# A change to a kernel

A Trainium2 kernel in Tile. Each change is traced through the code before it is run; then its result is given, and at the end why.

## The inputs

From the reference program:

~~~python
D_MODEL = 1024
BATCH = 1
SEQ = 1024
DEPTH = 2
GRID_W = 64
CTX_LEN = 256
N_HEADS_A = 4
DH_A = 64
DV_A = 2 * DH_A
WIDTH_A = N_HEADS_A * DV_A
N_HEADS_B = 4
DK_B = 64
DV_B = 64
WIDTH_BK = N_HEADS_B * DK_B
WIDTH_B = N_HEADS_B * DV_B
FN_GROUPS = 4
FN_GROUP_DIM = 64
WIDTH_C = FN_GROUPS * FN_GROUP_DIM
MIX_WIDTH = WIDTH_A + WIDTH_B + WIDTH_C
PROJ_SIZES = (WIDTH_A, WIDTH_A, WIDTH_A, WIDTH_BK, WIDTH_BK, WIDTH_BK, WIDTH_B, WIDTH_B, WIDTH_C)
PROJ_WIDTH = 3 * WIDTH_A + 3 * WIDTH_BK + 2 * WIDTH_B + WIDTH_C
D_FF = 2816
CONV_W = 3
Q_BLOCK = 128
CHUNK = 64
ROPE_BASE = 10000.0
EPS = 1e-6
kernel_name = 'hybrid_diffattn_hgrn2_fnet_convffn_dit'
_drawn_inputs = setup_inputs
def setup_inputs(seed: int = 0) -> dict:
    key = jax.random.key(seed)
    ks = jax.random.split(key, 20)
    f32 = jnp.float32
    def nrm(k, shape, s):
        return s * jax.random.normal(k, shape, f32)
    return {
        'x': nrm(ks[0], (BATCH, SEQ, D_MODEL), 1.0),
        'c': nrm(ks[1], (BATCH, D_MODEL), 1.0),
        'ctx': nrm(ks[2], (BATCH, CTX_LEN, D_MODEL), 1.0),
        'c_ctx': nrm(ks[3], (D_MODEL,), 1.0),
        'w_ada': nrm(ks[4], (DEPTH, D_MODEL, 6 * D_MODEL), 0.5 * D_MODEL ** -0.5),
        'b_ada': nrm(ks[5], (DEPTH, 6 * D_MODEL), 0.02),
        'norm1_w': 1.0 + nrm(ks[6], (DEPTH, D_MODEL), 0.05),
        'norm2_w': 1.0 + nrm(ks[7], (DEPTH, D_MODEL), 0.05),
        'w_in': nrm(ks[8], (DEPTH, D_MODEL, PROJ_WIDTH), D_MODEL ** -0.5),
        'lam_qk': nrm(ks[9], (DEPTH, 4, DH_A), 0.1),
        'subln_w': 1.0 + nrm(ks[10], (DEPTH, DV_A), 0.05),
        'lb_param': nrm(ks[11], (DEPTH, 2, WIDTH_BK), 0.5),
        'hgrn_norm_w': 1.0 + nrm(ks[12], (DEPTH, DV_B), 0.05),
        'w_fnet': nrm(ks[13], (DEPTH, WIDTH_C, WIDTH_C), WIDTH_C ** -0.5),
        'w_out': nrm(ks[14], (DEPTH, MIX_WIDTH, D_MODEL), MIX_WIDTH ** -0.5),
        'w_up': nrm(ks[15], (DEPTH, D_MODEL, 2 * D_FF), D_MODEL ** -0.5),
        'conv_w': jnp.array([0.0, 1.0, 0.0], f32)[None, :, None] + nrm(ks[16], (DEPTH, CONV_W, 2 * D_FF), 0.2),
        'conv_b': nrm(ks[17], (DEPTH, 2 * D_FF), 0.02),
        'w_down': nrm(ks[18], (DEPTH, D_FF, D_MODEL), D_FF ** -0.5),
        'final_norm_w': 1.0 + nrm(ks[19], (D_MODEL,), 0.05),
    }
def setup_inputs(seed=0):
    import zlib
    import numpy as np
    out = dict(_drawn_inputs(seed))
    spreads = {}
    factors = {'norm1_w': 2.907,
     'lam_qk': 8.0,
     'subln_w': 4.249,
     'hgrn_norm_w': 8.0,
     'conv_b': 6.539,
     'norm2_w': 4.65}
    for name, (base, spread) in spreads.items():
        noise = np.random.default_rng([zlib.crc32(name.encode()), seed]).standard_normal(out[name].shape)
        drawn = base * np.exp(spread * noise) if base else spread * noise
        out[name] = __import__('jax').numpy.asarray(drawn.astype(out[name].dtype))
    for name, factor in factors.items():
        out[name] = (out[name] * factor).astype(out[name].dtype)
    return out
~~~

## The kernel

This version passes the check below. Parts that the changes do not touch are left out, as marked.

~~~python
import math
from contextlib import ExitStack
import concourse.bass as bass
import concourse.tile as tile
from concourse import mybir
from concourse._compat import with_exitstack
F32 = mybir.dt.float32
F32R = mybir.dt.float32r
AF = mybir.ActivationFunctionType
ALU = mybir.AluOpType
AX = mybir.AxisListType
PSUM = bass.MemoryType.PSUM
P = 128
D = 1024
KD = D // P
CTX = 256
LAT = 1024
T = CTX + LAT
DEPTH = 2
NH = 4
DH = 64
CH = 64
NLEV = 7
SG = 256
EB, AHEAD, PC = 2, 1, 1
DFF = 2816
NF = DFF // P
EPS = 1e-6
LAT_CH = [(256, 512), (768, 512)]
CTX_CH = [(0, 256)]
SM = {}
_n = 0
for _l in range(DEPTH):
    for _name, _w in (("b_ada", 48), ("n1", 8), ("n2", 8), ("cw", 132), ("cb", 44), ("sub", 1), ("hg", 1), ("lb", 4)):
        SM[_name, _l] = _n
        _n += _w
SM["fin"] = _n
SM["c"] = _n + 8
NSM = _n + 24
CST = {}
# ... lines 41 to 44 left out
NCST = _n
ROPE_ORDER = [*range(0, 16), *range(32, 48), *range(16, 32), *range(48, 64)]
W_TILES = [*range(8), *range(12, 18), *range(20, 24)]
WT = {n: i for i, n in enumerate(W_TILES)}
def segs(chunks):
    return [(t0 + a, SG) for t0, n in chunks for a in range(0, n, SG)]
def cap(t, off, *dims):
    a = t[:, :] if len(t.shape) == 2 else t
    return bass.AP(a.tensor, a.offset + off, [list(a.ap[0])] + [list(d) for d in dims])
@with_exitstack
def backbone(ctx: ExitStack, tc: tile.TileContext, xt, cvec, wada, wada0, win, winv, wout, wup, wdown, wfn,
             small, lam4, cst, rope, dft, chm, out, dbg=None):
    nc = tc.nc
    V, S, G, PE, DMA = nc.vector, nc.scalar, nc.gpsimd, nc.tensor, nc.sync
    cp = ctx.enter_context(tc.tile_pool(name="const", bufs=1))
    wp = ctx.enter_context(tc.tile_pool(name="w", bufs=3))
    dp = ctx.enter_context(tc.tile_pool(name="dram", bufs=1, space=bass.MemoryType.DRAM))
    cs = cp.tile([P, NCST], F32, name="cs")
    sm = cp.tile([P, NSM], F32, name="sm")
    DMA.dma_start(out=sm, in_=small)
    DMA.dma_start(out=cs, in_=cst)
    def C(name):
        o, w = CST[name]
        return cs[:, o:o + w]
    ident, ones, bdiag = C("id"), C("ones"), C("bd")
    eps_t = cp.tile([P, 1], F32, name="eps_t")
    V.memset(eps_t, EPS)
    one_t = cp.tile([P, 1], F32, name="one_t")
    V.memset(one_t, 1.0)
    vd = [dp.tile([3, T, 256], F32, name=f"vd{l}") for l in range(DEPTH)]
    pj = [dp.tile([NH, 2, P, T], F32, name=f"pj{l}") for l in range(DEPTH)]
    ud = [dp.tile([2, P, T], F32, name=f"ud{l}") for l in range(DEPTH)]
    mgd = [dp.tile([8, P, T], F32, name=f"mgd{l}") for l in range(DEPTH)]
    xsd = dp.tile([KD, P, T], F32, name="xsd")
    csd = dp.tile([2, D], F32, name="csd")
    mod = [[cp.tile([P, 48], F32, name=f"mod{l}_{s}") for s in range(2)] for l in range(DEPTH)]
    scl = [[cp.tile([P, 16], F32, name=f"scl{l}_{s}") for s in range(2)] for l in range(DEPTH)]
    nlam = cp.tile([P, DEPTH], F32, name="nlam")
    subw = cp.tile([P, DEPTH], F32, name="subw")
    lbt = cp.tile([P, 3, 4], F32, name="lbt")
    def mark(label):
        if dbg is not None:
            dbg(label)
    def modcol(l, s, part, k):
        return mod[l][s][:, part * 8 + k: part * 8 + k + 1]
    def load_w(src, n=1024):
        raw = wp.tile([P, 1024], F32, tag="wr", bufs=2, name="wr")
        DMA.dma_start(out=raw[:, :n], in_=src)
        hi = wp.tile([P, 1024], F32R, tag="wh", name="wh")
        S.copy(out=hi[:, :n], in_=raw[:, :n])
        lo = wp.tile([P, 1024], F32R, tag="wl", bufs=2, name="wl")
        G.tensor_tensor(out=lo[:, :n], in0=raw[:, :n], in1=hi[:, :n], op=ALU.subtract)
        return hi, lo
    def terms3(kw):
        first, second = [], []
        for w, c, h in kw:
            first += [(w[0][:, c:c + P], h[0]), (w[0][:, c:c + P], h[1])]
            second.append((w[1][:, c:c + P], h[0]))
        return first + second
    def ada_tiles(pool, l, s, tiles, cb, eng_of, bufs=2):
        for n in tiles:
            raw = pool.tile([P, D], F32, tag="adaw", bufs=bufs, name="adaw")
            DMA.dma_start(out=raw, in_=wada[l, n])
            for si in s:
                acc = mod[l][si][:, n:n + 1]
                junk = pool.tile([P, D], F32, tag="adaj", bufs=1, name="adaj")
                if eng_of() is V:
                    V.scalar_tensor_tensor(out=junk, in0=raw, scalar=1.0, in1=cb[si], op0=ALU.mult, op1=ALU.mult, accum_out=acc)
                else:
                    G.tensor_tensor(out=junk, in0=raw, in1=cb[si], op=ALU.mult)
                    S.activation(out=junk, in_=junk, func=AF.Copy, accum_out=acc)
    def ada_start(pool, psp):
        row = pool.tile([2, D], F32, tag="crow", bufs=1, name="crow")
        DMA.dma_start(out=row, in_=cvec)
        S.activation(out=row, in_=row, func=AF.Silu)
        DMA.dma_start(out=csd, in_=row)
        ct = pool.tile([P, KD, 2], F32, tag="ct", bufs=1, name="ct")
        silu = S.activation(out=ct, in_=sm[:, SM["c"]:SM["c"] + 16].rearrange("p (k s) -> p k s", s=2), func=AF.Silu)
        with tc.issue_after(silu.ins):
            S.preload_act_table_set("natural_log_exp_and_others")
        for i in range(12):
            n0 = (i // 2) * 2 + (i % 2) * 8 if i < 8 else 2 * i
            w = pool.tile([P, KD, 256], F32, tag="adaw", bufs=3, name="adaw")
            DMA.dma_start(out=w, in_=wada0[i])
            ps = psp.tile([P, 2, 2], F32, tag="ada", bufs=2, name="adap")
            for j in range(2):
                for k in range(KD):
                    PE.matmul(ps[:, j, :], lhsT=w[:, k, j * P:(j + 1) * P], rhs=ct[:, k, :], start=(k == 0), stop=(k == KD - 1))
            o = SM["b_ada", 0] + n0
            for s in range(2):
                V.tensor_tensor(out=mod[0][s][:, n0:n0 + 2], in0=ps[:, :, s], in1=sm[:, o:o + 2], op=ALU.add)
                if i < 8 and i % 2:
                    mod_scale(0, s, 0, n0 - 8, n0 - 6)
    def load_c(pool, n):
        cb = []
        for s in range(n):
            t = pool.tile([P, D], F32, tag=f"cb{s}", bufs=1, name="cb")
            DMA.dma_start(out=t, in_=csd[s].partition_broadcast(P))
            cb.append(t)
        return cb
    def mod_bias(l, s, n0, n1):
        o = SM["b_ada", l]
        V.tensor_tensor(out=mod[l][s][:, n0:n1], in0=mod[l][s][:, n0:n1], in1=sm[:, o + n0:o + n1], op=ALU.add)
    def mod_scale(l, s, which, k0=0, k1=KD):
        o = SM["n1" if which == 0 else "n2", l]
        part = 1 if which == 0 else 4
        V.scalar_tensor_tensor(out=scl[l][s][:, which * 8 + k0:which * 8 + k1], in0=mod[l][s][:, part * 8 + k0:part * 8 + k1],
                               scalar=1.0, in1=sm[:, o + k0:o + k1], op0=ALU.add, op1=ALU.mult)
    def ranges(with_ctx):
        return [(256, 1024, 0)] + ([(0, 256, 1)] if with_ctx else [])
    class Rstd:
        def __init__(self, with_ctx, acc, tmp):
            self.lo = 0 if with_ctx else CTX
            self.with_ctx, self.acc, self.tmp, self.n = with_ctx, acc, tmp, 0
        def add(self, x, chunks=None):
            r = slice(self.lo, T)
            if self.n == 0:
                S.activation(out=self.acc[:, r], in_=x[:, r], func=AF.Square)
            else:
                sq = self.tmp()
                S.activation(out=sq[:, r], in_=x[:, r], func=AF.Square)
                V.tensor_tensor(out=self.acc[:, r], in0=self.acc[:, r], in1=sq[:, r], op=ALU.add)
            self.n += 1
        def finish(self, psp, tags=("gl", "gc"), nbuf=(3, 2)):
            acc = self.acc
            pl = psp.tile([P, 1024], F32, tag=tags[0], bufs=nbuf[0], name="ssl")
            for i, (t0, n) in enumerate(LAT_CH):
                PE.matmul(pl[:, i * 512:i * 512 + n], lhsT=ones, rhs=acc[:, t0:t0 + n], start=True, stop=True)
            if self.with_ctx:
                pc = psp.tile([P, 256], F32, tag=tags[1], bufs=nbuf[1], name="ssc")
                PE.matmul(pc, lhsT=ones, rhs=acc[:, 0:256], start=True, stop=True)
            for t0, n, s in ranges(self.with_ctx):
                S.activation(out=acc[:, t0:t0 + n], in_=(pl if s == 0 else pc), func=AF.Ln, scale=1.0 / D, bias=eps_t)
                S.activation(out=acc[:, t0:t0 + n], in_=acc[:, t0:t0 + n], func=AF.Exp, scale=-0.5)
            return acc
    def modulated(xs, rs, l, which, with_ctx, tmp, hp):
        lo = 0 if with_ctx else CTX
        hs = []
        for k in range(KD):
            t = tmp()
            hh = hp.tile([P, T], F32R, tag=f"hh{k}", name="hh")
            hl = hp.tile([P, T], F32R, tag=f"hl{k}", name="hl")
# ... lines 187 to 201 left out
    def mixers(l, hs, hpool, xsrc, ada):
        last = l == DEPTH - 1
# ... lines 204 to 206 left out
        epool = tc.tile_pool(name=f"stage{l}", bufs=2, side="right")
        ep = epool.__enter__()
        with tc.tile_pool(name=f"psg{l}", bufs=3, space=PSUM) as psg:
            def gemm(nt, chunks, evac):
                w = load_w(win[l, nt])
                for t0, n in chunks:
                    ps = psg.tile([P, 512], F32, tag="g", name="g")
                    for i, (a, b) in enumerate(terms3([(w, k * P, hs[k]) for k in range(KD)])):
                        PE.matmul(ps[:, :n], lhsT=a, rhs=b[:, t0:t0 + n], start=(i == 0), stop=(i == 3 * KD - 1))
                    evac(ps[:, :n], t0, n)
            def gemm_v(j):
# ... lines 218 to 224 left out
                for i in range(T // P):
                    ps = psg.tile([P, 512], F32, tag="g", name="gv")
                    for m, (_, a, b) in enumerate(terms):
                        PE.matmul(ps[:, :256], lhsT=a[:, i * P:(i + 1) * P], rhs=b, start=(m == 0), stop=(m == len(terms) - 1))
                    st = ep.tile([P, 512], F32, tag="st", name="st")
                    S.copy(out=st[:, :256], in_=ps[:, :256])
                    DMA.dma_start(out=vd[l][j, i * P:(i + 1) * P, :], in_=st[:, :256])
            def spill(dst):
                def f(ps, t0, n):
                    st = ep.tile([P, 512], F32, tag="st", name="st")
                    S.copy(out=st[:, :n], in_=ps)
                    DMA.dma_start(out=dst[:, t0:t0 + n], in_=st[:, :n])
                return f
            def head(h):
                gemm(4 + h, both, spill(pj[l][h, 0]))
                gemm(h, qch, spill(pj[l][h, 1]))
            with tc.tile_pool(name=f"psx{l}", bufs=5, space=PSUM) as psx:
                with tc.tile_pool(name=f"hgrn{l}", bufs=1, side="right") as gp:
# ... lines 243 to 254 left out
                zpools = [tc.tile_pool(name=f"za{l}", bufs=1, side="right")]
                zps = [zpools[0].__enter__()]
                rpool = tc.tile_pool(name=f"rope{l}", bufs=2, side="right")
                rpp = rpool.__enter__()
                zls = {}
                def ztiles(i):
                    zl = zps[i].tile([P, 2, T], F32R, tag="zl", name="zl")
                    V.memset(zl[64:128, 0, :].bitcast(F32), 0.0)
                    V.memset(zl[0:64, 1, :].bitcast(F32), 0.0)
                    zls[i] = zl
                rows = (slice(0, 64), slice(64, 128))
                def late(h):
                    zk = zps[h % 2].tile([P, 2, T], F32R, tag="zk", name="zk")
                    zq = zps[h % 2].tile([P, 2, T], F32R, tag="zq", name="zq")
                    zl = zls[h % 2]
                    for isq in range(2):
                        for t0, n in (qch if isq else CTX_CH + LAT_CH):
                            cs_ = slice(t0, t0 + n)
                            raw = rpp.tile([P, 512], F32, tag="raw", bufs=1, name="raw")
                            DMA.dma_start(out=raw[:, :n], in_=pj[l][h, isq, :, cs_])
                            if t0 >= CTX:
                                rp = rpp.tile([P, 2, 512], F32, tag="rp", bufs=1, name="rp")
                                DMA.dma_start(out=rp, in_=rope[:, :, t0 - CTX:t0 - CTX + n])
                                rot = rpp.tile([P, 512], F32, tag="rot", bufs=1, name="rot")
# ... lines 279 to 283 left out
                            hi = rpp.tile([P, 512], F32R, tag="hi", bufs=1, name="hi")
                            lw = rpp.tile([P, 512], F32R, tag="lw", bufs=1, name="lw")
                            scale = DH ** -0.5 if isq else 1.0
                            S.activation(out=hi[:, :n], in_=raw[:, :n], func=AF.Copy, scale=scale)
                            V.scalar_tensor_tensor(out=lw[:, :n], in0=raw[:, :n], scalar=scale, in1=hi[:, :n], op0=ALU.mult, op1=ALU.subtract)
                            for c in range(2):
                                r, ro = rows[c], rows[1 - c]
                                to = [(zq, r, hi), (zq, ro, hi), (zl, r, lw)] if isq else [(zk, r, hi), (zk, ro, lw)]
                                for z, rr, part in to:
                                    DMA.dma_start(out=z[rr, c, cs_].bitcast(F32), in_=part[r, :n].bitcast(F32))
                    return zk, zq, zl
                mark("fnet")
                with tc.tile_pool(name=f"fnet{l}", bufs=1, side="right") as fp:
                    fnet(l, fp, psx, not last)
                    mark("fill2")
                    ztiles(0)
                    zs = [late(0)]
                    head(3)
                    gemm_v(1)
                hpool.__exit__(None, None, None)
        zpools.append(tc.tile_pool(name=f"zb{l}", bufs=1, side="right"))
        zps.append(zpools[1].__enter__())
        ztiles(1)
        MA = (4, 5, 6)
        with tc.tile_pool(name=f"mga{l}", bufs=len(MA), side="left") as mga:
            with tc.tile_pool(name=f"att{l}", bufs=2, side="left") as ap, tc.tile_pool(name=f"psa{l}", bufs=2, space=PSUM) as pst:
                mark("att")
                attention(l, ap, zs, lambda h: zs.append(late(h)), pst)
                mark("mga")
                ms = load_merge(l, MA, mga, last)
            zpools[1].__exit__(None, None, None)
            rpool.__exit__(None, None, None)
            zpools[0].__exit__(None, None, None)
            epool.__exit__(None, None, None)
            xpool = tc.tile_pool(name=f"x{l + 1}", bufs=1, side="right")
            xp = xpool.__enter__()
            xs = [xp.tile([P, T], F32, tag=f"x{k}", name="xs") for k in range(KD)]
            mark("wout")
            MB = (7, 0, 1, 2, 3)
            npool = tc.tile_pool(name=f"ns{l}", bufs=1, side="right")
            np_ = npool.__enter__()
            norm = Rstd(not last, np_.tile([P, T], F32, tag="acc", name="acc"), lambda: np_.tile([P, T], F32, tag="sq", bufs=2, name="sq"))
            with tc.tile_pool(name=f"mgb{l}", bufs=len(MB), side="left") as mgb, tc.tile_pool(name=f"psw{l}", bufs=8, space=PSUM) as psg:
                with tc.tile_pool(name=f"ada{l}", bufs=1, side="left") as pre:
                    if last:
                        ada(pre, 0)
                    ms += load_merge(l, MB, mgb, last)
                    wout_all(l, xs, ms, psg, xsrc, last, norm)
                    mark("ada")
                    ada(pre, 1)
        return xs, xpool, norm, npool
    def load_merge(l, ks, mgp, last):
        ms = []
        for k in ks:
            mh = mgp.tile([P, T], F32R, tag="mh", name="mh")
            ml = mgp.tile([P, T], F32R, tag="ml", name="ml")
            for t0, n in LAT_CH + ([] if last else CTX_CH):
                raw = mgp.tile([P, 512], F32, tag="mraw", bufs=2, name="mraw")
                DMA.dma_start(out=raw[:, :n], in_=mgd[l][k, :, t0:t0 + n])
                S.copy(out=mh[:, t0:t0 + n], in_=raw[:, :n])
                G.tensor_tensor(out=ml[:, t0:t0 + n], in0=raw[:, :n], in1=mh[:, t0:t0 + n], op=ALU.subtract)
            ms.append((k, (mh, ml)))
        return ms
    def wout_all(l, xs, ms, psg, xsrc, last, norm):
        lo = 256 if last else 0
        for d in range(KD):
            DMA.dma_start(out=xs[d][:, lo:], in_=xsrc[d][:, lo:])
            w = load_w(wout[l, d])
            for t0, n in LAT_CH + ([] if last else CTX_CH):
                ps = psg.tile([P, 512], F32, tag="g", name="g")
                for i, (a, b) in enumerate(terms3([(w, k * P, m) for k, m in ms])):
                    PE.matmul(ps[:, :n], lhsT=a, rhs=b[:, t0:t0 + n], start=(i == 0), stop=(i == 3 * KD - 1))
                V.scalar_tensor_tensor(out=xs[d][:, t0:t0 + n], in0=ps[:, :n], scalar=modcol(l, 0 if t0 else 1, 2, d), in1=xs[d][:, t0:t0 + n],
                                       op0=ALU.mult, op1=ALU.add)
            norm.add(xs[d])
    def logsig(gp, ps, n, want_m):
        w = gp.tile([P, 512], F32, tag="w", bufs=2, name="w")
        S.activation(out=w[:, :n], in_=ps, func=AF.Abs)
        S.activation(out=w[:, :n], in_=w[:, :n], func=AF.Exp, scale=-1.0)
        S.activation(out=w[:, :n], in_=w[:, :n], func=AF.Ln, bias=one_t)
        g = gp.tile([P, 512], F32, tag="g", bufs=2, name="g")
        V.scalar_tensor_tensor(out=g[:, :n], in0=ps, scalar=0.0, in1=w[:, :n], op0=ALU.min, op1=ALU.subtract)
        if want_m:
            V.scalar_tensor_tensor(out=w[:, :n], in0=ps, scalar=0.0, in1=w[:, :n], op0=ALU.max, op1=ALU.add)
        return g, w
    def hgrn_pair(l, p, gp, psx, gemm, gemm_v, both, qch):
        last = l == DEPTH - 1
        NCK = T // CH
        kk = gp.tile([P, 2, T], F32, tag="kk", name="kk")
        uw = gp.tile([P, 2, T], F32, tag="uw", name="uw")
        tb = gp.tile([P, 2, NCK], F32, tag="tb", name="tb")
        q = gp.tile([P, T], F32, tag="q", name="q")
        vt = gp.tile([P, T // P, P], F32, tag="vt", name="vt")
        ds = gp.tile([P, 2, NCK, CH], F32, tag="ds", name="ds")
# ... lines 378 to 398 left out
        def qev(ps, t0, n):
            S.copy(out=q[:, t0:t0 + n], in_=ps)
        def gev(ps, t0, n):
            g, _ = logsig(gp, ps, n, False)
            S.activation(out=g[:, :n], in_=g[:, :n], func=AF.Exp)
            V.tensor_tensor(out=g[:, :n], in0=ps, in1=g[:, :n], op=ALU.mult)
            DMA.dma_start(out=mgd[l][4 + p, :, t0:t0 + n], in_=g[:, :n])
# ... lines 406 to 413 left out
        for t0, n in segs(both):
            g0, ng = t0 // P, n // P
            kt = gp.tile([P, 2, SG], F32, tag="A", bufs=2, name="kt")
# ... lines 417 to 423 left out
            for g in range(0, ng, 2):
                tp = psx.tile([P, 2, 2, P], F32, tag="x", name="tp")
# ... lines 426 to 428 left out
                ts = gp.tile([P, 2, 2, P], F32, tag="kts", bufs=2, name="kts")
                S.copy(out=ts, in_=tp)
                kts.append(ts)
            dps = [psx.tile([P, 4, 2, CH], F32, tag="x", name="dps") for _ in range(2)]
# ... lines 433 to 442 left out
        dec = gp.tile([P, 2, NCK], F32, tag="dec", name="dec")
        S.activation(out=dec, in_=tb, func=AF.Exp)
# ... lines 445 to 450 left out
        before = [{orders[d][i]: orders[d][i - 1] for i in range(1, NCK)} for d in range(2)]
        qp = gp.tile([P, 2, 2, SG], F32, tag="qp", name="qp")
        V.memset(qp[0:64, :, 1, :], 0.0)
        V.memset(qp[64:128, :, 0, :], 0.0)
        for t0, n in segs(qch):
            g0, ng, c0, nk = t0 // P, n // P, t0 // CH, n // CH
            e2 = gp.tile([P, 2, SG], F32, tag="A", bufs=2, name="e2")
# ... lines 458 to 468 left out
            for lev in range(NLEV):
                A = gp.tile([P, SG], F32, tag=f"LA{lev}", bufs=1, name="LA")
                if lev < NLEV - 1:
                    m = 1 << lev
                    nb = n // (2 * m)
                    B = gp.tile([P, SG], F32, tag=f"LB{lev}", bufs=1, name="LB")
                    E = gp.tile([P, 2, SG], F32, tag="E", bufs=2, name="E")
# ... lines 476 to 491 left out
            for g in range(ng):
                for h in range(2):
                    sp = psx.tile([P, NLEV, CH], F32, tag="x", name="sp")
# ... lines 495 to 499 left out
                    mk = gp.tile([P, NLEV, CH], F32, tag="mk", bufs=2, name="mk")
                    V.tensor_tensor(out=mk, in0=sp, in1=C("mask").rearrange("p (l t) -> p l t", t=CH), op=ALU.mult)
                    sc = gp.tile([P, CH], F32, tag="sc", bufs=4, name="sc")
                    V.tensor_reduce(out=sc, in_=mk.rearrange("p l t -> p t l"), axis=AX.X, op=ALU.add)
                    scs[g, h] = sc
            o = gp.tile([P, SG], F32, tag="o", bufs=1, name="o")
            for g in range(ng):
                for j in range(2):
                    c = c0 + 2 * g + j
                    ops = psx.tile([P, CH], F32, tag="x", name="ops")
# ... lines 510 to 519 left out
            sq = gp.tile([P, SG], F32, tag="sq", bufs=1, name="sq")
            S.activation(out=sq[:, :n], in_=o[:, :n], func=AF.Square)
            ss = psx.tile([P, 512], F32, tag="x", name="ss")
# ... lines 523 to 526 left out
            gt = gp.tile([P, SG], F32, tag="gt", bufs=1, name="gt")
            DMA.dma_start(out=gt[:, :n], in_=mgd[l][4 + p, :, t0:t0 + n])
            V.scalar_tensor_tensor(out=o[:, :n], in0=o[:, :n], scalar=sm[:, hw:hw + 1], in1=gt[:, :n], op0=ALU.mult, op1=ALU.mult)
            rec = gp.tile([P, SG], F32, tag="rec", bufs=1, name="rec")
            V.tensor_tensor(out=rec[:, :n], in0=o[:, :n], in1=sq[:, :n], op=ALU.mult)
            DMA.dma_start(out=mgd[l][4 + p, :, t0:t0 + n], in_=rec[:, :n])
    def fnet(l, fp, psx, with_ctx):
        wf = fp.tile([P, 2, 256], F32, name="wf")
        DMA.dma_start(out=wf, in_=wfn[l])
        cm = fp.tile([P, 2, 2, P], F32, name="cm")
        DMA.dma_start(out=cm, in_=chm)
        alt = fp.tile([P, 512], F32, name="alt")
        DMA.dma_start(out=alt, in_=dft[2, 0, :, 0, :])
        for t0, L, s in ranges(with_ctx):
            H = L // 2
            nl = H // P
            dm = fp.tile([P, 2, 4, 512], F32, tag="dm", name="dm")
# ... lines 544 to 547 left out
            for i in range(2):
                u = fp.tile([P, 1024], F32, tag="u", name="u")
                DMA.dma_start(out=u[:, :L], in_=ud[l][i, :, t0:t0 + L])
                ue = fp.tile([P, 512], F32, tag="ue", bufs=2, name="ue")
                uo = fp.tile([P, 512], F32, tag="uo", name="uo")
# ... lines 553 to 557 left out
                ve = fp.tile([P, 4, 2, P], F32, tag="ve", name="ve")
                for lt in range(0, nl, 2):
                    n2 = min(2, nl - lt)
                    vp = psx.tile([P, 2, 2, P], F32, tag="x", name="vp")
# ... lines 562 to 566 left out
                u2 = fp.tile([P, 2], F32, tag="u2", bufs=2, name="u2")
                V.tensor_copy(out=u2[:, 0:1], in_=u[:, H:H + 1])
                junk = fp.tile([P, 512], F32, tag="ue", bufs=2, name="junk")
# ... lines 570 to 572 left out
                sp = psx.tile([P, 2], F32, tag="x", name="sp2")
                PE.matmul(sp, lhsT=cm[:, s, 0, :], rhs=u2, start=True, stop=True)
                s2 = fp.tile([P, 2], F32, tag="s2", bufs=2, name="s2")
                V.tensor_copy(out=s2, in_=sp)
                pq = [psx.tile([P, 512], F32, tag="x", name="pq") for _ in range(2)]
# ... lines 578 to 580 left out
                pt = fp.tile([P, 512], F32, tag="ue", bufs=2, name="pt")
                V.scalar_tensor_tensor(out=pt[:, :H], in0=alt[:, :H], scalar=s2[:, 0:1], in1=pq[0][:, :H], op0=ALU.mult, op1=ALU.add)
                y = fp.tile([P, 1024], F32, tag="y", bufs=2, name="y")
# ... lines 584 to 587 left out
            for nt in range(2):
                for c0 in range(0, L, 512):
                    n = min(512, L)
                    fps = psx.tile([P, 512], F32, tag="x", name="fps")
                    for i in range(2):
                        PE.matmul(fps[:, :n], lhsT=wf[:, i, nt * P:(nt + 1) * P], rhs=ys[i][:, c0:c0 + n], start=(i == 0), stop=(i == 1))
                    fo = fp.tile([P, 512], F32, tag="ue", bufs=2, name="fo")
                    S.copy(out=fo[:, :n], in_=fps[:, :n])
                    DMA.dma_start(out=mgd[l][6 + nt, :, t0 + c0:t0 + c0 + n], in_=fo[:, :n])
    def attention(l, ap, zs, more, pst):
        last = l == DEPTH - 1
        q0 = 256 if last else 0
        def prep(h):
            if len(zs) == h:
                more(h)
            zk, zq, zl = zs[h]
            vt = ap.tile([P, T // P, P], F32, tag="vt", name="vt")
            DMA.dma_start(out=vt, in_=vd[l][h // 2, :, h % 2 * P:(h % 2 + 1) * P].rearrange("(g p) v -> p g v", p=P))
            oh = ap.tile([P, 10, P], F32, tag="oh", name="oh")
            st = ap.tile([P, 4, 10], F32, tag="st", name="st")
            heads[h] = {"zk": zk, "zq": zq, "zl": zl, "vt": vt, "oh": oh, "st": st}
        def post(h):
# ... lines 610 to 616 left out
            for b0 in range(a, b, 4):
                nb = min(4, b - b0)
                tp = pst.tile([P, 512], F32, tag="t", name="tp")
                for j in range(nb):
                    PE.transpose(tp[:, j * P:(j + 1) * P], oh[:, b0 + j, :], ident)
                mo = ap.tile([P, 512], F32, tag="mo", name="mo")
                S.activation(out=mo[:, :nb * P], in_=tp[:, :nb * P], func=AF.Copy, scale=subw[:, l:l + 1])
                DMA.dma_start(out=mgd[l][h, :, b0 * P:(b0 + nb) * P], in_=mo[:, :nb * P])
        def scores(h, qt):
# ... lines 626 to 630 left out
            mx = ap.tile([P, 6], F32, tag="mx", bufs=4, name="mx")
            for c in range(2):
                sp = pst.tile([P, 1536], F32, tag="s", name="sp")
# ... lines 634 to 639 left out
                e = ap.tile([P, T], F32, tag=f"e{c}", bufs=EB, name="e")
# ... lines 641 to 643 left out
        def values(h, qt, nk, mx, es_):
# ... lines 645 to 653 left out
            at = ap.tile([P, 10, P], F32, tag="at", name="at")
            for b in range(0, nk // P, 4):
                nb = min(4, nk // P - b)
                tp = pst.tile([P, 512], F32, tag="t", name="tp")
# ... lines 658 to 660 left out
            op = pst.tile([P, P], F32, tag="t", name="op")
            for j in range(nk // P):
                PE.matmul(op, lhsT=at[:, j, :], rhs=vt[:, j, :], start=(j == 0), stop=(j == nk // P - 1))
            V.tensor_copy(out=oh[:, qt, :], in_=op)
            jk = ap.tile([P, P], F32, tag="jk", name="jk")
            S.activation(out=jk, in_=op, func=AF.Square, accum_out=st[:, 2, qt:qt + 1])
        heads = {}
        qts = list(range(q0 // P, 10))
# ... lines 669 to 671 left out
        def finish():
            h, qt, a = pend.pop(0)
            values(h, qt, *a)
            if qt == qts[-1]:
                post(h)
        for h, qt in work:
            if qt == qts[0]:
                mark(f"att{h}")
            pend.append((h, qt, scores(h, qt)))
            if h + 1 < NH and qt == qts[2]:
                prep(h + 1)
            if len(pend) > AHEAD:
                finish()
        while pend:
            finish()
    def gemm_t(psp, terms, with_ctx, evac):
        pl = psp.tile([P, 1024], F32, tag="gl", bufs=3, name="gl")
        nt = len(terms)
        for i, (t0, n) in enumerate(LAT_CH):
            for j, (a, b) in enumerate(terms):
                PE.matmul(pl[:, i * 512:i * 512 + n], lhsT=a, rhs=b[:, t0:t0 + n], start=(j == 0), stop=(j == nt - 1))
        pc = None
        if with_ctx:
            pc = psp.tile([P, 256], F32, tag="gc", bufs=2, name="gc")
            for j, (a, b) in enumerate(terms):
                PE.matmul(pc, lhsT=a, rhs=b[:, 0:256], start=(j == 0), stop=(j == nt - 1))
        evac(pl, 256, 1024, 0)
        if with_ctx:
            evac(pc, 0, 256, 1)
    def phase_c(l, xs, hs, psp, fp, norm, PART=2):
        last = l == DEPTH - 1
        lo = 256 if last else 0
        if True:
            cw, cb = SM["cw", l], SM["cb", l]
            def conv(nt):
                w = load_w(wup[l, nt])
                terms = terms3([(w, k * P, hs[k]) for k in range(KD)])
                cv = fp.tile([P, T], F32, tag="cv", bufs=3, name="cv")
                def tap(j):
                    return sm[:, cw + nt * 3 + j:cw + nt * 3 + j + 1]
                def ev(ps, t0, n, s):
                    S.activation(out=cv[:, t0:t0 + n], in_=ps, func=AF.Identity, scale=tap(1), bias=sm[:, cb + nt:cb + nt + 1])
                    V.scalar_tensor_tensor(out=cv[:, t0 + 1:t0 + n], in0=ps[:, 0:n - 1], scalar=tap(0), in1=cv[:, t0 + 1:t0 + n], op0=ALU.mult, op1=ALU.add)
                    V.scalar_tensor_tensor(out=cv[:, t0:t0 + n - 1], in0=ps[:, 1:n], scalar=tap(2), in1=cv[:, t0:t0 + n - 1], op0=ALU.mult, op1=ALU.add)
                gemm_t(psp, terms, not last, ev)
                return cv
            def up(f):
                g = conv(f)
                silu = S.activation(out=g[:, lo:], in_=g[:, lo:], func=AF.Silu)
                if f == NF - 1:
                    with tc.issue_after(silu.ins):
                        S.preload_act_table_set("natural_log_exp_and_others")
                v = conv(NF + f)
                V.tensor_tensor(out=v[:, lo:], in0=g[:, lo:], in1=v[:, lo:], op=ALU.mult)
                ah = fp.tile([P, T], F32R, tag="ah", bufs=PART + 1, name="ah")
                al = fp.tile([P, T], F32R, tag="al", bufs=PART + 1, name="al")
                S.copy(out=ah[:, lo:], in_=v[:, lo:])
                V.tensor_tensor(out=al[:, lo:], in0=v[:, lo:], in1=ah[:, lo:], op=ALU.subtract)
                return ah, al
            def down(fs, end=False):
                ws = [(load_w(wdown[l, f]), a) for f, a in fs]
                for d in range(KD):
                    terms = terms3([(w, d * P, act) for w, act in ws])
                    def ev(ps, t0, n, s, d=d):
                        V.scalar_tensor_tensor(out=xs[d][:, t0:t0 + n], in0=ps, scalar=modcol(l, s, 5, d), in1=xs[d][:, t0:t0 + n],
                                               op0=ALU.mult, op1=ALU.add)
                    gemm_t(psp, terms, not last, ev)
                    if end:
                        norm.add(xs[d])
            todo = []
            for f in range(NF):
                todo.append((f, up(f)))
                if len(todo) == PART + 1:
                    down(todo[:PART])
                    todo = todo[PART:]
            down(todo, True)
    turn = [0]
    def eng():
        turn[0] += 1
        return G if turn[0] % 3 == 1 else V
    xpool = tc.tile_pool(name="x0", bufs=1, side="right")
    xp = xpool.__enter__()
    xs = [xp.tile([P, T], F32, tag=f"x{k}", name="xs") for k in range(KD)]
    prepool = tc.tile_pool(name="pre0", bufs=1, side="right")
    pre = prepool.__enter__()
    pspool = tc.tile_pool(name="ps0", bufs=1, space=PSUM)
    ps0 = pspool.__enter__()
    n1 = tc.tile_pool(name="n1", bufs=1, side="right")
    np_ = n1.__enter__()
    hpool = tc.tile_pool(name="h0", bufs=1, side="left")
    hp = hpool.__enter__()
    mark("norm1_0")
    def ntmp():
        return np_.tile([P, T], F32, tag="t", bufs=2, name="t")
    norm = Rstd(True, np_.tile([P, T], F32, tag="acc", name="acc"), ntmp)
    for k in range(KD):
        DMA.dma_start(out=xs[k], in_=xt[k])
        norm.add(xs[k])
    rs = norm.finish(ps0, nbuf=(1, 1))
    mark("ada_first")
    ada_start(pre, ps0)
    mark("mod1_0")
    hs = modulated(xs, rs, 0, 0, True, ntmp, hp)
    if True:
        lq = pre.tile([P, DEPTH, 4, DH], F32, tag="lq", name="lq")
        DMA.dma_start(out=lq, in_=lam4)
        lt = pre.tile([P, DEPTH, 2, DH], F32, tag="lt", name="lt")
        V.tensor_tensor(out=lt, in0=lq[:, :, 0:4:2, :], in1=lq[:, :, 1:4:2, :], op=ALU.mult)
        ls = pre.tile([P, DEPTH, 2], F32, tag="ls", name="ls")
        V.tensor_reduce(out=ls, in_=lt, axis=AX.X, op=ALU.add)
        S.activation(out=ls, in_=ls, func=AF.Exp)
        for l in range(DEPTH):
            li = 0.8 - 0.6 * math.exp(-0.3 * l)
            V.tensor_tensor(out=nlam[:, l:l + 1], in0=ls[:, l, 1:2], in1=ls[:, l, 0:1], op=ALU.subtract)
            V.tensor_scalar(out=nlam[:, l:l + 1], in0=nlam[:, l:l + 1], scalar1=-li, scalar2=None, op0=ALU.add)
            V.tensor_scalar(out=subw[:, l:l + 1], in0=sm[:, SM["sub", l]:SM["sub", l] + 1], scalar1=1.0 - li, scalar2=None, op0=ALU.mult)
        x0, x1 = (sm[:, SM["lb", i]:SM["lb", i] + 4] for i in range(2))
        lw = pre.tile([P, 3, 4], F32, tag="lw", name="lw")
        V.tensor_tensor(out=lw[:, 0, :], in0=x0, in1=x1, op=ALU.max)
        V.tensor_tensor(out=lw[:, 1, :], in0=x0, in1=lw[:, 0, :], op=ALU.subtract)
        V.tensor_tensor(out=lw[:, 2, :], in0=x1, in1=lw[:, 0, :], op=ALU.subtract)
        lx = pre.tile([P, 3, 4], F32, tag="lx", name="lx")
        S.activation(out=lx[:, 1:3, :], in_=lw[:, 1:3, :], func=AF.Exp)
        V.tensor_tensor(out=lx[:, 0, :], in0=lx[:, 1, :], in1=lx[:, 2, :], op=ALU.add)
        S.activation(out=lx[:, 0, :], in_=lx[:, 0, :], func=AF.Ln)
        V.tensor_tensor(out=lbt[:, 0, :], in0=lw[:, 2, :], in1=lx[:, 0, :], op=ALU.subtract)
        V.tensor_tensor(out=lbt[:, 1, :], in0=lw[:, 1, :], in1=lx[:, 0, :], op=ALU.subtract)
        V.tensor_tensor(out=lbt[:, 2, :], in0=x0, in1=x1, op=ALU.subtract)
    for p_ in (n1, pspool, prepool, xpool):
        p_.__exit__(None, None, None)
    def ada0(pre, part):
        cb = load_c(pre, 2)
        for ll, tiles in ((0, range(24, 48)), (1, range(0, 16))):
            ada_tiles(pre, ll, (0, 1), tiles, cb, eng)
            for s in range(2):
                mod_bias(ll, s, tiles[0], tiles[-1] + 1)
                mod_scale(ll, s, 1 - ll)
    def ada1(pre, part):
        cb = load_c(pre, 1)
        n0, n1 = ((16, 24), (24, 48))[part]
        ada_tiles(pre, 1, (0,), range(n0, n1), cb, eng)
        mod_bias(1, 0, n0, n1)
        if part:
            mod_scale(1, 0, 1)
    for l in range(DEPTH):
        last = l == DEPTH - 1
        src = [xt[k] for k in range(KD)] if l == 0 else [xsd[k] for k in range(KD)]
        xs, xpool, norm, npool = mixers(l, hs, hpool, src, ada0 if l == 0 else ada1)
        pspool = tc.tile_pool(name=f"psbc{l}", bufs=1, space=PSUM)
        psp = pspool.__enter__()
        h2pool = tc.tile_pool(name=f"h2{l}", bufs=1, side="left")
        hp = h2pool.__enter__()
        mark(f"norm2_{l}")
        with tc.tile_pool(name=f"n2{l}", bufs=2, side="right") as n2:
            rs = norm.finish(psp)
            hs = modulated(xs, rs, l, 1, not last, lambda: n2.tile([P, T], F32, tag="t", name="t"), hp)
        npool.__exit__(None, None, None)
        mark(f"ffn_{l}")
        fpool = tc.tile_pool(name=f"ffn{l}", bufs=2, side="right")
        fp = fpool.__enter__()
        def ftmp():
            return fp.tile([P, T], F32, tag="cv", bufs=3, name="t")
        norm = Rstd(not last, fp.tile([P, T], F32R, tag="ah", bufs=3, name="acc").bitcast(F32), ftmp)
        phase_c(l, xs, hs, psp, fp, norm)
        rs = norm.finish(psp)
        h2pool.__exit__(None, None, None)
        if not last:
            mark("norm1_1")
            for k in range(KD):
                DMA.dma_start(out=xsd[k][:, CTX:], in_=xs[k][:, CTX:])
            hpool = tc.tile_pool(name=f"h{l + 1}", bufs=1, side="left")
            hs = modulated(xs, rs, l + 1, 0, True, ftmp, hpool.__enter__())
        else:
            mark("final")
            for k in range(KD):
                o = ftmp()
                V.scalar_tensor_tensor(out=o[:, CTX:], in0=xs[k][:, CTX:], scalar=sm[:, SM["fin"] + k:SM["fin"] + k + 1], in1=rs[:, CTX:],
                                       op0=ALU.mult, op1=ALU.mult)
                DMA.dma_start(out=out[k], in_=o[:, CTX:])
        for p_ in (fpool, pspool, xpool):
            p_.__exit__(None, None, None)
def _constants(np):
    f32 = np.float32
    cst = np.zeros((P, NCST), f32)
    def put(name, a):
        o, w = CST[name]
        cst[:, o:o + w] = a
# ... lines 859 to 865 left out
    for lev in range(NLEV - 1):
        m = 1 << lev
        mk[:, lev] = (s[:, None] // (2 * m) == t[None] // (2 * m)) & (s[:, None] // m != t[None] // m)
    mk[:, NLEV - 1] = s[:, None] == t[None]
    put("mask", mk.reshape(P, -1))
    put("rst", (np.arange(512) % CH != 0)[None])
    half = DH // 2
    inv = (10000.0 ** (-np.arange(0, half, 2, dtype=np.float64) / half)).astype(f32)
    pos_r = np.repeat(np.arange(LAT // 64), 64).astype(f32)
    pos_c = np.tile(np.arange(64), LAT // 64).astype(f32)
# ... lines 876 to 882 left out
    for si, L in enumerate((LAT, CTX)):
        H = L // 2
        ij = (np.arange(H)[:, None] * np.arange(H)[None]) % L
        for a, f in enumerate((np.cos, np.sin)):
            m = f(2 * np.pi * ij / L)
            dft[a, si, :, :H // P, :H] = m.reshape(H // P, P, H).transpose(1, 0, 2)
    dft[2, 0, :, 0:2, :] = np.where(np.arange(1024) % 2 == 0, 1.0, -1.0).reshape(1, 2, 512)
    ij = (np.arange(64)[:, None] * np.arange(64)[None]) % 64
    chm = np.zeros((P, 2, 2, P), f32)
    for si, L in enumerate((LAT, CTX)):
        for a, f in enumerate((np.cos, np.sin)):
            chm[:, si, a] = np.kron(np.eye(2), f(2 * np.pi * ij / 64)) / math.sqrt(64 * L)
    return cst, rope, dft, chm
def _layout(np, i):
    A = np.ascontiguousarray
    i = {k: np.asarray(v) for k, v in i.items()}
    def wt(w):
        l, k, n = w.shape
        return A(w.reshape(l, k // P, P, n // P, P).transpose(0, 3, 2, 1, 4)).reshape(l, n // P, P, k)
    def cols(v):
        return v.reshape(-1, P).T
    xt = np.concatenate([i["ctx"][0], i["x"][0]], axis=0).T.reshape(KD, P, T)
    small = np.zeros((P, NSM), np.float32)
    for l in range(DEPTH):
        def put(name, a):
            small[:, SM[name, l]:SM[name, l] + a.shape[1]] = a
        put("b_ada", cols(i["b_ada"][l]))
        put("n1", cols(i["norm1_w"][l]))
        put("n2", cols(i["norm2_w"][l]))
        put("cw", i["conv_w"][l].reshape(3, 44, P).transpose(2, 1, 0).reshape(P, 132))
        put("cb", cols(i["conv_b"][l]))
        put("sub", i["subln_w"][l].reshape(P, 1))
        put("hg", np.concatenate([i["hgrn_norm_w"][l]] * 2).reshape(P, 1))
        put("lb", i["lb_param"][l].reshape(4, P).T)
    small[:, SM["fin"]:SM["fin"] + 8] = cols(i["final_norm_w"])
    small[:, SM["c"]:SM["c"] + 16] = np.stack([cols(i["c"][0]), cols(i["c_ctx"])], axis=-1).reshape(P, 16)
    cst, rope, dft, chm = _constants(np)
    qk = np.arange(i["w_in"].shape[2])
    qk[:1024] = (np.arange(16)[:, None] * DH + np.array(ROPE_ORDER)[None]).reshape(-1)
    return {
        "xt": A(xt),
        "cvec": A(np.stack([i["c"][0], i["c_ctx"]])),
        "wada": A(i["w_ada"].transpose(0, 2, 1)).reshape(DEPTH, 48, P, D),
        "wada0": A(i["w_ada"][0, :, :3072].reshape(KD, P, 12, 256)[:, :, [0, 4, 1, 5, 2, 6, 3, 7, 8, 9, 10, 11]].transpose(2, 1, 0, 3)),
        "win": A(wt(i["w_in"][:, :, qk])[:, W_TILES]),
        "winv": A(np.stack([i["w_in"][:, :, c:c + 256].reshape(DEPTH, 2, 4, P, 256).transpose(0, 1, 3, 2, 4).reshape(DEPTH, 2, P, 1024)
                            for c in (1024, 1280, 2304)], axis=1)),
        "wout": wt(i["w_out"]),
        "wup": wt(i["w_up"]),
        "wdown": A(i["w_down"].reshape(DEPTH, NF, P, D)),
        "wfn": A(i["w_fnet"].reshape(DEPTH, 2, P, 256).transpose(0, 2, 1, 3)),
        "small": small,
        "lam4": A(np.broadcast_to(i["lam_qk"][None], (P, DEPTH, 4, DH))),
        "cst": cst, "rope": rope, "dft": dft, "chm": chm,
    }
def kernel(**inputs):
    import numpy as _np
    import concourse.bacc as _bacc
    import concourse.tile as _tile
    from concourse import mybir as _mybir
    from concourse.bass_utils import run_bass_kernel_spmd as _run
    nc = _bacc.Bacc("TRN2", target_bir_lowering=False, num_devices=1)
    arrays = _layout(_np, inputs)
    args = {k: nc.dram_tensor(k, a.shape, _mybir.dt.from_np(a.dtype), kind="ExternalInput").ap() for k, a in arrays.items()}
    args["out"] = nc.dram_tensor("out", (KD, P, LAT), _mybir.dt.float32, kind="ExternalOutput").ap()
# ... lines 948 to 950 left out
    o = r.results[0]["out"]
    return _np.ascontiguousarray(o.reshape(D, LAT).T).reshape(1, LAT, D)
~~~

## The check

Each version is built for the chip and then run in the instruction-level simulator with its race detector on. The run must end, and the outputs must be finite and agree with the reference within bounds. A version can fail by a data race, a semaphore race, a deadlock, NaN or inf, wrong values, a read of memory that it has not written, or a refusal by the build. The simulator fills memory that was never written with NaN and refuses most reads of bytes that still belong to an earlier tile. Tile gives a tile its slot at its first write; tiles of one tag take their slots in the order in which the code first writes them, while other ready work may be reordered; a deadlock over slots is found when the kernel is built.

## Change 1, to the kernel above

~~~diff
--- before.py
+++ after.py
@@ -5,6 +5,7 @@
 from concourse import mybir
 from concourse._compat import with_exitstack
 F32 = mybir.dt.float32
+BF16 = mybir.dt.bfloat16
 F32R = mybir.dt.float32r
 AF = mybir.ActivationFunctionType
 ALU = mybir.AluOpType
@@ -122,19 +123,46 @@
         silu = S.activation(out=ct, in_=sm[:, SM["c"]:SM["c"] + 16].rearrange("p (k s) -> p k s", s=2), func=AF.Silu)
         with tc.issue_after(silu.ins):
             S.preload_act_table_set("natural_log_exp_and_others")
-        for i in range(12):
-            n0 = (i // 2) * 2 + (i % 2) * 8 if i < 8 else 2 * i
+        for i in range(8):
+            n0 = (i // 2) * 2 + (i % 2) * 8
             w = pool.tile([P, KD, 256], F32, tag="adaw", bufs=3, name="adaw")
             DMA.dma_start(out=w, in_=wada0[i])
-            ps = psp.tile([P, 2, 2], F32, tag="ada", bufs=2, name="adap")
+            ps = psp.tile([2, 256], F32, tag="ada", bufs=2, name="adap")
+            for k in range(KD):
+                PE.matmul(ps, lhsT=ct[:, k, :], rhs=w[:, k, :], start=(k == 0), stop=(k == KD - 1))
+            r = pool.tile([2, 256], F32, tag="adar", bufs=2, name="adar")
+            S.copy(out=r, in_=ps)
+            tp = psp.tile([P, 2, 2], F32, tag="adat", bufs=2, name="adat")
             for j in range(2):
-                for k in range(KD):
-                    PE.matmul(ps[:, j, :], lhsT=w[:, k, j * P:(j + 1) * P], rhs=ct[:, k, :], start=(k == 0), stop=(k == KD - 1))
+                PE.transpose(tp[:, j, :], r[:, j * P:(j + 1) * P], ident[0:2, 0:2])
             o = SM["b_ada", 0] + n0
             for s in range(2):
-                V.tensor_tensor(out=mod[0][s][:, n0:n0 + 2], in0=ps[:, :, s], in1=sm[:, o:o + 2], op=ALU.add)
-                if i < 8 and i % 2:
+                V.tensor_tensor(out=mod[0][s][:, n0:n0 + 2], in0=tp[:, :, s], in1=sm[:, o:o + 2], op=ALU.add)
+                if i % 2:
                     mod_scale(0, s, 0, n0 - 8, n0 - 6)
+    def ada_quarters(pool, l, s, tiles):
+        part = pool.tile([P, len(s), 4, len(tiles)], F32, tag=f"part{len(s)}{len(tiles)}", bufs=1, name="part")
+        for q in range(4):
+            cb = []
+            for si in s:
+                t = pool.tile([P, 256], F32, tag=f"cq{si}", bufs=1, name="cq")
+                DMA.dma_start(out=t, in_=csd[si, q * 256:(q + 1) * 256].partition_broadcast(P))
+                cb.append(t)
+            for i, n in enumerate(tiles):
+                raw = pool.tile([P, 256], F32, tag="adaq", bufs=2, name="adaq")
+                DMA.dma_start(out=raw, in_=wada[l, n, :, q * 256:(q + 1) * 256])
+                for si in s:
+                    junk = pool.tile([P, 256], BF16, tag="adaj", bufs=1, name="adaj")
+                    V.scalar_tensor_tensor(out=junk, in0=raw, scalar=1.0, in1=cb[si], op0=ALU.mult, op1=ALU.mult,
+                                           accum_out=part[:, si, q, i:i + 1])
+                yield
+        n0, n1 = tiles[0], tiles[-1] + 1
+        for si in s:
+            m = mod[l][si][:, n0:n1]
+            V.tensor_tensor(out=m, in0=part[:, si, 0], in1=part[:, si, 1], op=ALU.add)
+            for q in (2, 3):
+                V.tensor_tensor(out=m, in0=m, in1=part[:, si, q], op=ALU.add)
+            mod_bias(l, si, n0, n1)
     def load_c(pool, n):
         cb = []
         for s in range(n):
@@ -325,12 +353,11 @@
             norm = Rstd(not last, np_.tile([P, T], F32, tag="acc", name="acc"), lambda: np_.tile([P, T], F32, tag="sq", bufs=2, name="sq"))
             with tc.tile_pool(name=f"mgb{l}", bufs=len(MB), side="left") as mgb, tc.tile_pool(name=f"psw{l}", bufs=8, space=PSUM) as psg:
                 with tc.tile_pool(name=f"ada{l}", bufs=1, side="left") as pre:
-                    if last:
-                        ada(pre, 0)
+                    mark("ada")
+                    ada(pre)
+                    mark("wout")
                     ms += load_merge(l, MB, mgb, last)
                     wout_all(l, xs, ms, psg, xsrc, last, norm)
-                    mark("ada")
-                    ada(pre, 1)
         return xs, xpool, norm, npool
     def load_merge(l, ks, mgp, last):
         ms = []
@@ -698,7 +725,7 @@
         evac(pl, 256, 1024, 0)
         if with_ctx:
             evac(pc, 0, 256, 1)
-    def phase_c(l, xs, hs, psp, fp, norm, PART=2):
+    def phase_c(l, xs, hs, psp, fp, norm, rest, PART=2):
         last = l == DEPTH - 1
         lo = 256 if last else 0
         if True:
@@ -741,6 +768,8 @@
             todo = []
             for f in range(NF):
                 todo.append((f, up(f)))
+                for _ in range(32 if f < 1 else 10):
+                    next(rest, None)
                 if len(todo) == PART + 1:
                     down(todo[:PART])
                     todo = todo[PART:]
@@ -799,24 +828,25 @@
         V.tensor_tensor(out=lbt[:, 2, :], in0=x0, in1=x1, op=ALU.subtract)
     for p_ in (n1, pspool, prepool, xpool):
         p_.__exit__(None, None, None)
-    def ada0(pre, part):
+    def ada0(pre):
         cb = load_c(pre, 2)
-        for ll, tiles in ((0, range(24, 48)), (1, range(0, 16))):
-            ada_tiles(pre, ll, (0, 1), tiles, cb, eng)
+        for n0, n1 in ((16, 24), (24, 40)):
+            ada_tiles(pre, 0, (0, 1), range(n0, n1), cb, eng)
             for s in range(2):
-                mod_bias(ll, s, tiles[0], tiles[-1] + 1)
-                mod_scale(ll, s, 1 - ll)
-    def ada1(pre, part):
-        cb = load_c(pre, 1)
-        n0, n1 = ((16, 24), (24, 48))[part]
-        ada_tiles(pre, 1, (0,), range(n0, n1), cb, eng)
-        mod_bias(1, 0, n0, n1)
-        if part:
-            mod_scale(1, 0, 1)
+                mod_bias(0, s, n0, n1)
+        for s in range(2):
+            mod_scale(0, s, 1)
+    def ada_rest(pool):
+        yield from ada_quarters(pool, 0, (0, 1), range(40, 48))
+        yield from ada_quarters(pool, 1, (0, 1), range(0, 16))
+        for s in range(2):
+            mod_scale(1, s, 0)
+        yield from ada_quarters(pool, 1, (0,), range(16, 48))
+        mod_scale(1, 0, 1)
     for l in range(DEPTH):
         last = l == DEPTH - 1
         src = [xt[k] for k in range(KD)] if l == 0 else [xsd[k] for k in range(KD)]
-        xs, xpool, norm, npool = mixers(l, hs, hpool, src, ada0 if l == 0 else ada1)
+        xs, xpool, norm, npool = mixers(l, hs, hpool, src, ada0 if l == 0 else lambda pre: None)
         pspool = tc.tile_pool(name=f"psbc{l}", bufs=1, space=PSUM)
         psp = pspool.__enter__()
         h2pool = tc.tile_pool(name=f"h2{l}", bufs=1, side="left")
@@ -832,7 +862,10 @@
         def ftmp():
             return fp.tile([P, T], F32, tag="cv", bufs=3, name="t")
         norm = Rstd(not last, fp.tile([P, T], F32R, tag="ah", bufs=3, name="acc").bitcast(F32), ftmp)
-        phase_c(l, xs, hs, psp, fp, norm)
+        rpool = tc.tile_pool(name=f"rest{l}", bufs=1, side="right")
+        phase_c(l, xs, hs, psp, fp, norm, iter(()) if last else ada_rest(rpool.__enter__()))
+        if not last:
+            rpool.__exit__(None, None, None)
         rs = norm.finish(psp)
         h2pool.__exit__(None, None, None)
         if not last:
@@ -923,7 +956,7 @@
         "xt": A(xt),
         "cvec": A(np.stack([i["c"][0], i["c_ctx"]])),
         "wada": A(i["w_ada"].transpose(0, 2, 1)).reshape(DEPTH, 48, P, D),
-        "wada0": A(i["w_ada"][0, :, :3072].reshape(KD, P, 12, 256)[:, :, [0, 4, 1, 5, 2, 6, 3, 7, 8, 9, 10, 11]].transpose(2, 1, 0, 3)),
+        "wada0": A(i["w_ada"][0, :, :2048].reshape(KD, P, 8, 256)[:, :, [0, 4, 1, 5, 2, 6, 3, 7]].transpose(2, 1, 0, 3)),
         "win": A(wt(i["w_in"][:, :, qk])[:, W_TILES]),
         "winv": A(np.stack([i["w_in"][:, :, c:c + 256].reshape(DEPTH, 2, 4, P, 256).transpose(0, 1, 3, 2, 4).reshape(DEPTH, 2, P, 1024)
                             for c in (1024, 1280, 2304)], axis=1)),
~~~

### Trace

1. The diff, in order.
 - `BF16` is added.
 - `ada_start`: 8 trips instead of 12. PSUM `ada` becomes [2,256], SBUF tag `adar` is [2,256] with 2 bufs, and PSUM `adat` is [P,2,2] with 2 bufs. The matmul operands are swapped, then two transposes.
 - New generator `ada_quarters`: tags `part28`, `part216`, `part132`, `cq0`, `cq1`, `adaq` and a BF16 `adaj`. It reads `csd` and `wada` and writes `mod`.
 - `mixers`: one `ada(pre)` call ahead of `load_merge`.
 - `phase_c`: takes `rest` and pulls it 32 times at f=0, then 10 times per f.
 - `ada0` covers tiles 16..39 of layer 0, `ada_rest` is new, and `ada1` gives way to a lambda.
 - Pool `rest0` sits on the right, inside `ffn0`.
 - `wada0` has 8 blocks.

2. Weight blocks. `[:, :, :2048]`-wide data reshaped to (8,128,8,256), picked as [0,4,1,5,2,6,3,7], gives [8,P,KD,256]. i=0: n0=0, block 0, tiles 0,1. i=1: n0=8, block 4, columns 1024.., tiles 8,9. i=4: n0=4, block 2. i=7: n0=14, block 7, tiles 14,15. Every index agrees with its block. `mod_scale(0, s, 0, n0 - 8, n0 - 6)` at i=1 covers k 0..1 and reads mod 8..9, just written.

3. New matmul. lhsT `ct[:, k, :]` is [128,2] and rhs `w[:, k, :]` is [128,256], so the output is [2,256], fp32, 1 KiB, inside one bank. The 8 steps form one group with start at k=0, and no other group is in that bank. `S.copy(out=r, in_=ps)` is ScalarE reading PSUM, which is legal.

4. Transposes. Input [2,128] with `ident[0:2, 0:2]` gives [128,2] in `tp[:, j, :]`, so tp is [p, j, s]. Does the second transpose harm the first? It may clear has_written bits, but the Trainium skill's PSUM page says clearing touches bits, not data, and nothing accumulates there. `tp[:, :, s]` is [P,2] against `sm[:, o:o + 2]`. Only one input is from PSUM, so it is legal.

5. PSUM in `ps0`: gl 2 banks, gc 1, ada 2, adat 2, so 7 of 8. It fits.

6. SBUF at the start: x0 40960, h0 81920, w 28672, n1 15360, pre (crow 4096, ct 64, adaw 24576, lq 2048, lt 1024, small items about 200), plus adar 2048: about 200970 of about 212,800. About 12000 remains for constants, more than step 11 needs.

7. Who writes each mod column before its read? Layer 0: 0..15 from `ada_start`. 16..23 (gate, `modcol(l, ..., 2, d)` in `wout_all`) come from `ada0`, now called before `wout_all`. Parts 3 and 4 (24..39) are in the second range, and `mod_scale(0, s, 1)` follows their bias. `csd` is written in `ada_start` by the DMA of `row`, which stays; Tile orders the DRAM reads after it.

8. Part 5 (40..47) is read by `down`. `ada_quarters(pool, 0, (0, 1), range(40, 48))` yields 8×4 = 32 times. At f=0, 32 pulls leave the generator suspended at its last yield, so the sum and `mod_bias` have not been emitted. Does `down` come first? It fires when `len(todo) == 3`, after the pulls of f=2. Pull 33 is the first one at f=1 and emits the tail. The write precedes the read in program order.

9. The rest. Yields total 32 + 64 + 128 = 224, and pull 225 emits the final tail and `mod_scale(1, 0, 1)`. Pulls are 32 + 21·10 = 242. The generator therefore finishes at f=21 (f=20 has reached 232), inside `rest0`. Layer 1 norm1 needs mod[1][0..1] columns 0..15 and `scl` part 0: `mod_scale(1, s, 0)` for both s after tail 96. Layer 1 needs only s=0 afterwards, as `last` drops the context. Range 16..47 with s=(0,) covers parts 2..5.

10. Shapes of the sums. `part[:, si, q, i:i + 1]` is [P,1], with si within len(s) in each call. `part[:, si, 0]` is [P,len(tiles)], matching `m`. All 4·len(tiles) columns of each si are written before the tail reads them. `accum_out` writes with no earlier contents, as the old `acc` column did; each quarter has its own column, so nothing relies on carrying over. Tags differ by digits: 28, 216, 132. `wada[l, n, :, q * 256:(q + 1) * 256]` is [P,256] and in bounds.

11. SBUF in ffn0 is tight, in bytes. x 8·5120 = 40960; h20 16·5120 = 81920; w 7·4096 = 28672; ffn 9·5120 = 46080; sum 197632. rest: cq 2048, adaq 2048, adaj 512, parts 256+512+512 = 1280, sum 5888. Total 203520, leaving about 9,300. Constants: sm 516·4 = 2064, mod 768, scl 256, the small ones about 200, so near 3300. The visible cs names (id, ones, bd at 128, mask 448, rst 512) give 1344·4 = 5376. That leaves about 600 bytes. The `CST` lines are left out, so a further 128-wide entry would fit and two would not; no printed use shows another.

12. BF16 `junk`: is it low-precision accumulation? The accumulating operand `part` is F32, and junk is never read. VectorE computes in fp32, and a bf16 output in SBUF is legal. Whether a builder check looks at `out` rather than `accum_out` is not shown. If the sum took rounded products, the error would be some 1e-3 relative at most; the Trainium skill states fp32 internal compute.

13. Slots. `cq0`/`cq1`, `adaj` and `adaq` rotate: each new DMA into `cq` waits on the previous quarter's V reads, all earlier in V's order. No V read of a later tile is needed to free them, so there is no cycle. `part` tiles have one slot each and a single use.

14. Pools. `rest0` is entered after `ffn0` and left before it, so the right-side stack order holds. For layer 1 it is never entered and `iter(())` returns None through `next(rest, None)`. The layer 1 `ada1` pool is opened with no tile; nothing printed reads from it.

15. `mod[1]` is written during phase_c(0) and first read in `modulated(xs, rs, l + 1, 0, ...)`, after the generator ends. The V writes to `mod[0]` 40..47 and the modcol reads are ordered by Tile's tracking.

16. Weighing: no certain fault appears. The remaining risks are about 600 bytes of SBUF in ffn0 and the BF16 scratch output. The riskiest new access is `modcol(l, s, 5, d)` in the first `down`, closed by pull 33 in `for _ in range(32 if f < 1 else 10)` at f=1. The forecast is a pass.

Verdict before the run: it passes the check (chance of passing: 82 in 100).

### Result

The version passed the check.

## Why change 1 passed

A near version read memory that it had not written, or went out of bounds:

~~~text
RuntimeError: Attempt to read data for sbuf tensor mod1_0_83 (id: 12) accessed memory that's uninitialized
~~~

From that version to this one:

~~~diff
--- before.py
+++ after.py
@@ -769,5 +769,5 @@
             for f in range(NF):
                 todo.append((f, up(f)))
-                for _ in range(32 if f < 1 else 8):
+                for _ in range(32 if f < 1 else 10):
                     next(rest, None)
                 if len(todo) == PART + 1:
~~~

The rule comes from the code: a generator emits its instructions only as far as it is pulled. `ada_rest` yields 32 + 64 + 128 = 224 times. Pull 225 emits the last sums, `mod_bias` and `mod_scale(1, 0, 1)`. With `32 if f < 1 else 10`, `phase_c` makes 32 + 21·10 = 242 pulls and reaches pull 225 at f=20.

The near version's `8` makes 32 + 21·8 = 200 pulls. It stops 104 yields into the 128 of `ada_quarters(pool, 1, (0,), range(16, 48))`. Only `part` has been filled, so columns 16..47 of `mod[1][0]` are never written. Layer 1 has no fallback, because its `ada` is `lambda pre: None`. The message names `mod1_0`. The read is likely `modcol(l, 0 if t0 else 1, 2, d)` in `wout_all`, column 16 for d=0.

Columns 0..15 were safe in both versions, since their tail comes at pull 97. Layer 0's part 5 was safe too: pull 33 falls at f=1, and the first `down` follows the pulls of f=2. In the kernel before the change, `ada1` wrote columns 16..23 ahead of `wout_all` and 24..47 after it, with no pull count to satisfy.

On a chip. No chip run of this version is shown, and a pass in the simulator leaves that open.

The trace in hindsight. The forecast was right. Step 9 decided it by setting the pulls against the yields, and step 8 closed the earlier deadline for part 5. Step 9 is false in "finishes at f=21": pulls reach 222 after f=19 and 232 after f=20, so pull 225 falls at f=20. Step 15 is false in saying that `mod[1]` is first read in `modulated`: `mod_bias` and `mod_scale(1, s, 0)` already read it inside the generator, at pull 97, after the sums that write it, so the conclusion stands. The final weighing named the first `down` as riskiest, whereas the near version broke on the total that step 9 counts. Step 11 rested on the left-out `CST` widths, and step 12 left open whether a builder check refuses the BF16 `junk`. The pass settles both for the build, and the step 12 error size stays a guess.

To carry over. When straight-line setup becomes a generator pulled from another loop, count the total pulls against yields plus one for the code after the last yield, and check each tail's pull number against the first read of what it writes.
